# A change to a kernel

A Trainium2 kernel in raw Bass. Each change is traced through the code before it is run; then its result is given, and at the end why.

## The inputs

From the reference program:

~~~python
D_MODEL = 2048
BATCH = 1
SEQ = 256
DEPTH = 2
HEAD_DIM = 128
ROPE_THETA = 10000.0
NORM_EPS = 1e-6
A_HEADS = 8
A_WIDTH = A_HEADS * HEAD_DIM
DIL_CONFIGS = ((128, 1), (512, 4), (2048, 16))
B_HEADS = 4
B_VDIM = 2 * HEAD_DIM
B_WIDTH = B_HEADS * B_VDIM
Q_BLOCK = 128
C_HEADS = D_MODEL // HEAD_DIM
C_WIDTH = C_HEADS * HEAD_DIM
MOBA_BLOCK = 256
MOBA_TOPK = 3
MOBA_Q_CHUNK = 16
AB_IN = 3 * A_WIDTH + 3 * B_WIDTH + (A_WIDTH + B_WIDTH)
C_IN = 4 * C_WIDTH
N_AB = (DEPTH + 1) // 2
N_C = DEPTH // 2
DEPTH_2 = 1
GRID_W = 64
CTX_LEN = 256
EPS = 1e-6
D_SGU = D_MODEL // 4
SGU_HEADS = 4
SGU_HD = D_SGU // SGU_HEADS
SGU_CHUNK = 128
D_MLSTM = D_MODEL // 2
MLSTM_HEADS = 4
MLSTM_HD = D_MLSTM // MLSTM_HEADS
MLSTM_CHUNK = 128
QK_CONV = 3
D_POOL = D_MODEL // 4
POOL_WINDOWS = (2, 4, 8, 16)
POOL_GC = D_POOL // len(POOL_WINDOWS)
N_GATES = 2 * 2 * MLSTM_HEADS
OFF_U = 0
OFF_V = OFF_U + D_SGU
OFF_P = OFF_V + D_SGU
OFF_Q = OFF_P + D_POOL
OFF_O = OFF_Q + D_MLSTM
def setup_inputs(seed=0):
    out = dict(first_inputs(seed))
    for name, value in second_inputs(seed + 1).items():
        if name != "x":
            out[name + "_2"] = value
    return out
def setup_inputs(seed=0):
    import zlib
    import numpy as np
    out = dict(_drawn_inputs(seed))
    spreads = {}
    factors = {'norm_ab': 3.896,
     'subln_ab': 7.206,
     'norm_c': 8.0,
     'final_norm': 2.671,
     'ctx_2': 4.337,
     'c_ctx_2': 4.682,
     'ada_b_2': 2.958,
     'norm_mix_2': 4.111,
     'norm_ffn_2': 19.4,
     'sgu_norm_2': 8.0,
     'sgu_b_2': 4.645,
     'mlstm_norm_2': 41.325,
     'pool_scale_2': 3.379,
     'qk_conv_2': 3.021}
    for name, (base, spread) in spreads.items():
        noise = np.random.default_rng([zlib.crc32(name.encode()), seed]).standard_normal(out[name].shape)
        drawn = base * np.exp(spread * noise) if base else spread * noise
        out[name] = __import__('jax').numpy.asarray(drawn.astype(out[name].dtype))
    for name, factor in factors.items():
        out[name] = (out[name] * factor).astype(out[name].dtype)
    return out
~~~

## The kernel

This version passes the check below. Parts that the changes do not touch are left out, as marked.

~~~python
import math
from contextlib import ExitStack
import numpy as np
import concourse.bass as bass
from concourse import mybir
F32, F32R, BF16 = mybir.dt.float32, mybir.dt.float32r, mybir.dt.bfloat16
I32, U32 = mybir.dt.int32, mybir.dt.uint32
ALU, ACT, AX = mybir.AluOpType, mybir.ActivationFunctionType, mybir.AxisListType
P = 128
S = 256
T = S // P
D = 2048
# ... lines 13 to 25 left out
PH, PK, NK = 8, 16, 128
RING = 6
BATCH = 32
DIL = ((128, 1), (512, 4), (2048, 16))
def shape_constants():
# ... lines 31 to 37 left out
    eye = np.eye(P, dtype=np.float32)
# ... lines 39 to 63 left out
def kernel_body(nc, A, out):
    ctx = ExitStack()
    with ctx:
        BASE = 16512
        H_AT = BASE
        X_AT = H_AT + 65536
        XT_AT = X_AT + 16384
        RAW_AT = XT_AT + 32768
        WS_AT = RAW_AT + 32768
        C_AT = WS_AT + 32768
        cursor = [C_AT]
        def at(name, shape, offset, dt=F32):
            return nc.alloc_sbuf_tensor_at(name, shape, dt, offset=offset)
        def const(name, shape, dt=F32):
            t = at(name, shape, cursor[0], dt)
            size = int(np.prod(shape[1:])) * (2 if dt == BF16 else 4)
# ... lines 80 to 82 left out
        def sem(name):
            return ctx.enter_context(nc.semaphore(name))
# ... lines 85 to 94 left out
        eye = const("eye_sb", [P, P])
# ... lines 96 to 153 left out
        rows_of = [{n: at(f"row_c_{n}", [MH, 2, S], RAW_AT + 16384 + i * 2048) for i, n in enumerate(("i", "f", "b", "m", "a_true", "nm_true", "wk", "wp"))}]
        rows_of[0]["th"] = at("row_c_th", [MH, 2, S], rot_at)
        rows = {n: at(f"row_{n}", [MH, 2, S], XT_AT + 16384 + i * 2048) for i, n in enumerate(("i", "f", "b", "m", "a_true", "nm_true", "wk", "wp"))}
        rows["th"] = at("row_th", [MH, 2, S], WS_AT + 12480)
        rows_of.append(rows)
        v_one = at("v_one", [P, T, MH, MD + 1], WS_AT)
        v_weighed = [at(f"v_weighed{i}", [P, MD + 1], WS_AT + 8256 + i * 1056) for i in range(2)]
        from_state = [at(f"from_state{i}", [P, MD + 1], WS_AT + 10368 + i * 1056) for i in range(2)]
        num = [at(f"num{i}", [P, MD + 1], WS_AT + 12480 + i * 1056) for i in range(2)]
        e_arg = [at(f"e_arg{i}", [P, P], WS_AT + 14592 + i * 512) for i in range(2)]
        p_t = [at(f"p_t{i}", [P, P], WS_AT + 15616 + i * 512) for i in range(2)]
        conv = [at(f"conv{i}", [P, S], WS_AT + 8256 + i * 1024) for i in range(2)]
# ... lines 166 to 168 left out
        sgu_w = at("sgu_w_sb", [P, 4, P], WS_AT + 10368)
        windows = at("windows_sb", [P, T, 4, S], WS_AT)
        pooled = [at(f"pooled{i}", [P, S], XT_AT + i * 1024) for i in range(4)]
        pool_w = at("pool_w_sb", [P, 4, P], XT_AT + 4096)
        pool_g = at("pool_g", [P, 512], XT_AT + 6144)
        sgu_g = at("sgu_g", [P, 512], rot_at)
        mlstm_g = at("mlstm_g", [P, 1024], WS_AT + 18432)
        square_v = at("square_v", [P, 512], conv_c_at)
        square_y = [at(f"square_y{i}", [P, MD], WS_AT + 26880 + i * 1024) for i in range(2)]
        full = at("full", [P, K, S], first_const)
        diag = at("diag", [P, T, P], rot_at)
        junk = at("junk", [P, T, N], WS_AT + 28672)
        parts = at("parts", [P, T, 3, D], H_AT + 40960, BF16)
        rest = at("rest", [P, 2, 512], RAW_AT + 24576)
        hf_rows = nc.dram_tensor("hf_rows", (3, S, D), BF16, kind="Internal").ap()
        x_rows = nc.dram_tensor("x_rows", (S, D), F32, kind="Internal").ap()
        key_s = [at(f"key_s{t}", [P, 16, NK], H_AT + 8192 + t * 8192) for t in range(T)]
        key_tail = at("key_tail", [P, 4, NK], XT_AT)
        key_late = at("key_late", [P, 4, NK], XT_AT + 24576)
        pq_t = [at(f"pq_t{i}", [P, T, 4, P], H_AT + 24576 + i * 4096) for i in range(2)]
        less = [at(f"less{t}", [P, 4, NK], o) for t, o in ((0, WS_AT + 16384), (1, XT_AT + 26624))]
        cand = [at(f"cand{t}", [P, PH, 64], o) for t, o in ((0, WS_AT + 18432), (1, XT_AT + 2048))]
# ... lines 191 to 208 stand in the diff
        gate_t = const("gate_t", [P, S])
        side_t = [const(f"side_t{i}", [P, S]) for i in range(2)]
        count128 = const("count128_sb", [P, P])
        one_row = const("one_row", [P, BATCH], BF16)
# ... lines 213 to 221 left out
        u_ring = at("u_ring", [P, 4, D], WS_AT)
        u_more = at("u_more", [P, 2, D], X_AT)
        placed_w = [at(f"placed_w{t}", [P, NK, P], o) for t, o in ((0, H_AT), (1, XT_AT))]
        v_raw = [at(f"v_raw{i}", [P, D], o) for i, o in enumerate((WS_AT + 16384, WS_AT + 24576, first_const, first_const + 8192))]
# ... lines 226 to 229 left out
        xe = [at(f"xe{t}", [P, D], XT_AT + t * 8192) for t in range(T)]
        last_w = at("last_w", [P, D], XT_AT + 16384)
# ... lines 232 to 235 left out
        bank = ctx.enter_context(nc.psum_tensor("bank", [P, 8, 512], F32))
        x_landed = [sem(f"x_landed{i}") for i in range(4)]
        eye_landed, c_landed, const_landed, aux_landed = (sem(n) for n in ("eye_landed", "c_landed", "const_landed", "aux_landed"))
        w_landed = [sem(f"w_landed{i}") for i in range(RAW)]
        out_stored = sem("out_stored")
        passed, passed_pool = sem("passed"), sem("passed_pool")
        raw_used = sem("raw_used")
        hi_ready = sem("hi_ready")
        chunk_multiplied = sem("chunk_multiplied")
        ada_landed = [sem(f"ada_landed{i}") for i in range(2)]
        ada_used = sem("ada_used")
        evacuated = sem("evacuated")
        norm_step, act_step = sem("norm_step"), sem("act_step")
        blocks_turned, hi_written, lo_written = sem("blocks_turned"), sem("hi_written"), sem("lo_written")
        second_ready = sem("second_ready")
        roped, qk_turned, qk_copied, scored, shifted = sem("roped"), sem("qk_turned"), sem("qk_copied"), sem("scored"), sem("shifted")
        exped, weighed, p_turned, p_copied, mixed, mix_taken = (sem(n) for n in ("exped", "weighed", "p_turned", "p_copied", "mixed", "mix_taken"))
        names = """silu_done acc_summed row_taken gates_multiplied ml_a ml_row ml_exp conv_turned convolved conv_silu conv_scaled
# ... lines 254 to 256 left out
            rings_free half_spread halves_read placed one_hot weights_taken indices_copied values_high values_split values_multiplied vw_high vw_low gelued wg_ready idx_ready mix_squared mix_varied mix_rooted z_weighed y_turned y_high y_low row_summed rows_cleared bias_row_landed row_multiplied x_scaled mod_ready gates_added decays_spread coefs_taken k_turned cols_taken y_ready last_added last_squared last_root last_rooted out_scaled sgu_landed gates_copied gates_turned u_gated pool_taken ml_stated sgu_w_landed windows_landed mlstm_g_landed"""
        (silu_done, acc_summed, row_taken, gates_multiplied, ml_a, ml_row, ml_exp, conv_turned, convolved, conv_silu, conv_scaled,
         upd_weighed, upd_multiplied, upd_taken, ml_weighted, ml_scored, ml_taken, ml_mixed, ml_exponent, ml_exped, ml_scaled,
         mix_ready, mix_multiplied, mix_scaled, mix_gelu, mix_square, out_root, out_square, full_ready, part_copied, part_rest, part_low,
         back_turned, hf_stored, pq_copied, pq_turned, keys_copied, keys_kept, keys_scored, gate_shifted, gate_exped, chosen, chosen_turned,
         rings_free, half_spread, halves_read, placed, one_hot, weights_taken, indices_copied, values_high, values_split, values_multiplied, vw_high, vw_low, gelued, wg_ready, idx_ready, mix_squared, mix_varied, mix_rooted, z_weighed, y_turned, y_high, y_low, row_summed, rows_cleared, bias_row_landed, row_multiplied, x_scaled, mod_ready, gates_added, decays_spread, coefs_taken, k_turned, cols_taken, y_ready, last_added, last_squared, last_root, last_rooted, out_scaled, sgu_landed, gates_copied, gates_turned, u_gated, pool_taken, ml_stated, sgu_w_landed, windows_landed, mlstm_g_landed) = (sem(n) for n in names.split())
# ... lines 263 to 268 stand in the diff
        plan = {}
        chunks = tiles = 0
# ... lines 271 to 283 left out
        def wide(ap, shape):
            return ap.broadcast_to(shape)
# ... lines 286 to 302 left out
        def take_h(act, g, n, s):
            act.wait_ge(chunk_multiplied, PRE + g["c0"] * KC + K * (n + 1))
            act.sem_inc(passed, 1)
# ... lines 306 to 308 left out
        def gemm_act(act, g, take=False):
            def tile(n, s, before=take):
                for kk in range(K):
# ... lines 312 to 317 left out
                    act.activation(w_hi[:, kk % WS, :], raw[:, q % RAW, kk % KC, :], ACT.Copy).then_inc(hi_ready, 1)
            tile(0, 0, False)
            pairs_then_rest(act, g["n"], tile, 1)
            if take:
                take_h(act, g, g["n"] - 1, (g["n"] - 1) % 2)
                if g["n"] % 2:
                    act.sem_inc(evacuated, 1)
# ... lines 325 to 338 left out
        def gemm_dve(dve, g, take=None):
# ... lines 340 to 342 left out
            def step(n, s, before=True):
# ... lines 344 to 445 left out
        def split_hi_act(act, g, s):
# ... lines 447 to 450 left out
            act.activation(w_hi[:, s % WS, :], raw[:, q % RAW, s % KC, :], ACT.Copy).then_inc(hi_ready, 1)
# ... lines 452 to 502 left out
        def modulate(dve, i, v, k, to, last=True):
# ... lines 504 to 506 left out
            if to < 2 and k == 0:
                done = dve.tensor_scalar(o, ada_ring[:, i % 2, :], c_col[:, v, 0:1], None, ALU.mult)
            else:
                done = dve.scalar_tensor_tensor(o, ada_ring[:, i % 2, :], c_col[:, v, k:k + 1], o, ALU.mult, ALU.add)
            if last:
                done.then_inc(ada_used, 1)
        GROUPS = {
            "ab": [dict(kind="difference", q=3072, k=4096, v=5120, z=7168), dict(kind="difference", q=3584, k=4608, v=5632, z=7680),
                   dict(kind="dilated", q=0, k=1024, v=2048, z=6144), dict(kind="dilated", q=512, k=1536, v=2560, z=6656)],
            "c": [dict(kind="causal", q=512 * i, k=2048 + 512 * i, v=4096 + 512 * i, z=6144 + 512 * i) for i in range(4)],
        }
        LAYER = {n: dict(name=n, groups=GROUPS[n], into=plan[n + "_in"], out=plan[n + "_out"], p0=8 * i) for i, n in enumerate(("ab", "c"))}
        COLUMNS = ("z", "q", "k", "v")
        NEGATIVE = {"dilated": dil_neg, "difference": cau_neg, "causal": cau_neg}
# ... lines 521 to 524 left out
        LEAD = 5
        def pair(L, p):
            g = L["groups"][p // 2]
            return dict(kind=g["kind"], n=L["p0"] + p, tile=L["into"]["t0"] + 4 * (p // 2),
                        **{c: g[c] + 256 * (p % 2) for c in COLUMNS})
# ... lines 530 to 538 stand in the diff
            if s < 32:
                return (s - 28) // 2, 14 + s % 2
            return s // 16, s % 16
        def layer_sp(sp, L):
            g = L["into"]
            w = weights[g["name"]].rearrange("(q k p) n -> q p k n", k=KC, p=P)
            for n in range(16):
                at_ = L["groups"][n // 4][COLUMNS[n % 4]]
# ... lines 547 to 700 left out
        def pairs_pe(pe, L, s):
            for p in range(8):
                b = begins(L, p)
# ... lines 704 to 707 left out
                if s == b + 10 + later(L, p):
                    turn_p_pe(pe, L, p)
                if s == b + 13 + later(L, p):
                    mix_pe(pe, L, p)
                if s == turns_y(L, p):
                    turn_y_pe(pe, L, p)
        def pairs_act(act, L, s):
            for p in range(8):
                b = begins(L, p) + LEAD
# ... lines 717 to 720 left out
                if s == b + 10 + later(L, p):
                    copy_p_act(act, L, p)
                if s == b + 15 and L["groups"][p // 2]["kind"] == "difference":
                    square_act(act, L, p)
                if s == b + 17 and L["groups"][p // 2]["kind"] == "difference":
                    root_act(act, p)
                if s == turns_y(L, p) + LEAD:
                    y_high_act(act, L, p)
        def pairs_dve(dve, L, s):
            for p in range(8):
                b = begins(L, p) + LEAD
# ... lines 732 to 737 left out
                    shift_dve(dve, L, p)
                if s == b + 7:
# ... lines 740 to 746 stand in the diff
        def rope_dve(dve, L, p, c):
            pr = pair(L, p)
            src = h[:, :, pr[c]:pr[c] + 256].rearrange("p t (h d) -> p t h d", h=2)
            r = rot[:, :, :].rearrange("p t (h d) -> p t h d", h=2)
            cos = wide(rope_cos[:, :, :].unsqueeze(2), [P, T, 2, HD])
            sin = wide(rope_sin[:, :, :].unsqueeze(2), [P, T, 2, HD])
# ... lines 753 to 760 left out
        def turn_qk_pe(pe, L, p):
# ... lines 762 to 766 left out
            for i, c in enumerate("qk"):
                for hh in range(2):
                    for t in range(T):
                        last = pe.transpose(bank[:, 4 + i, (hh * T + t) * P:(hh * T + t + 1) * P],
                                            h[:, t, pr[c] + hh * HD:pr[c] + (hh + 1) * HD], eye[:, :])
            last.then_inc(qk_turned, 1)
        def copy_qk_act(act, L, p):
            act.wait_ge(qk_turned, PRE + pair(L, p)["n"] + 1)
            for i in range(2):
                last = act.activation(qk_t[i][:, :, :].rearrange("p h n -> p (h n)"), bank[:, 4 + i, :], ACT.Copy)
# ... lines 777 to 870 left out
        def weigh_z_pool(pool, i):
            if LAYER["ab"]["groups"][i]["kind"] == "difference":
# ... lines 873 to 875 left out
                pool.tensor_tensor(z, z, wide(subln[:, :].unsqueeze(1).unsqueeze(1), [P, T, 2, 256]), ALU.mult).then_inc(z_weighed, 1)
# ... lines 877 to 905 left out
        def y_high_act(act, L, p):
            pr = pair(L, p)
            act.wait_ge(y_turned, pr["n"] + 1)
            act.activation(h_r[:, :, pr["q"]:pr["q"] + 256], bank[:, 4, :].rearrange("p (t n) -> p t n", t=T), ACT.Copy).then_inc(y_high, 1)
# ... lines 910 to 956 left out
        def take_row_act(act, i):
            act.wait_ge(row_multiplied, i + 1)
            act.activation(m_row[i][:, :].rearrange("p (c n) -> p c n", c=4), bank[:, 4:8, :], ACT.Copy).then_inc(row_taken, 1)
# ... lines 960 to 968 left out
        def block_high_act(act, v, g, scale, shift, high):
# ... lines 970 to 977 left out
            act.activation(group(high, g), xg[:, g % 2, :].rearrange("p (k n) -> p k n", k=4), ACT.Copy).then_inc(hi_written, 1)
# ... lines 979 to 996 left out
        def normalise_one_act(act, u, t, src, to):
            act.wait_ge(norm_step, PRE + 3 * u + 3)
            act.activation(to[:, t, :], src[:, t, :], ACT.Copy, scale=small[:, 6 + t:7 + t]).then_inc(second_ready, 1)
# ... lines 1000 to 1032 left out
        def ctx_gemm_pe(pe):
            g = plan["ctx"]
            for s in range(4 * K):
# ... lines 1036 to 1042 left out
                if s == 28:
                    pe.wait_ge(row_taken, 1)
# ... lines 1045 to 1048 left out
        def ctx_gemm_act(act):
            g = plan["ctx"]
            for s in range(4 * K):
# ... lines 1052 to 1069 left out
                if s == 28:
                    act.activation(wg_parts[:, :, 0:16], wg[:, :, :], ACT.Copy).then_inc(wg_ready, 1)
# ... lines 1072 to 1079 left out
        def ctx_gemm_dve(dve):
            g = plan["ctx"]
            for s in range(4 * K):
# ... lines 1083 to 1090 left out
                if s in (8, 10):
                    t = (s - 8) // 2
                    done = dve.scalar_tensor_tensor(x[:, t, :], x[:, t, :], small[:, 6 + t:7 + t], row_w[:, :], ALU.mult, ALU.mult)
                    if t:
                        done.then_inc(x_scaled, 1)
# ... lines 1096 to 1142 left out
        def lat_gemm_act(act):
# ... lines 1144 to 1181 left out
            act.sem_inc(evacuated, 1)
# ... lines 1183 to 1243 left out
        def gates_act(act, u):
            act.wait_ge(gates_multiplied, u + 1)
            act.activation(gates_raw[:, :], bank[0:32, 4, 0:S], ACT.Copy).then_inc(gates_copied, 1)
# ... lines 1247 to 1260 left out
        def ctx_conv_act(act, i):
# ... lines 1262 to 1265 left out
            act.activation(conv_c[i % 2][:, :], bank[:, 4 + i % 4, 0:S], ACT.Copy, scale=conv_w[:, 8 + i, 1:2]).then_inc(conv_scaled, 1)
# ... lines 1267 to 1275 left out
        def ctx_cols_pe(pe, g):
            t, half = g // 2, g % 2
# ... lines 1278 to 1281 left out
        def ctx_cols_act(act, g):
            t, half = g // 2, g % 2
            act.wait_ge(k_turned, g + 1)
            act.activation(h[:, t, CTX_K + half * N:CTX_K + (half + 1) * N], bank[:, 4 + g, :], ACT.Copy, scale=MD ** -0.5).then_inc(cols_taken, 1)
# ... lines 1286 to 1296 left out
        def ctx_weigh_act(act, j):
# ... lines 1298 to 1304 left out
            act.activation(v_weighed_c[j % 2][:, MD:MD + 1], coef(0, d, t, hh), ACT.Copy).then_inc(upd_weighed, 1)
# ... lines 1306 to 1340 left out
        def ml_rows_dve(dve, u):
# ... lines 1342 to 1385 left out
            for d in range(2):
                step = -1 if d else 1
# ... lines 1388 to 1392 left out
            dve.tensor_tensor(decay_x[:, :, :], wide(m_from[:, :, :].rearrange("h d c -> h (d c)").unsqueeze(2), [MH, 4, MH]),
                              wide(eye[0:MH, 0:MH].unsqueeze(1), [MH, 4, MH]), ALU.mult).then_inc(decays_spread, 1)
# ... lines 1395 to 1405 left out
        def row_exps_act(act, u):
            rows = rows_of[u]
            act.wait_ge(ml_row, 3 * u + 3)
            for d in range(2):
                step = -1 if d else 1
# ... lines 1411 to 1416 left out
            for d in range(2):
                step = -1 if d else 1
# ... lines 1419 to 1446 left out
        def conv_act(act):
            blocks = conv_blocks()
            exps = row_exps_act(act, 1)
            for i in range(len(blocks) + 1):
                if i < len(blocks):
# ... lines 1452 to 1454 left out
                    act.activation(conv[i % 2][:, :], bank[:, 4 + i % 4, 0:S], ACT.Copy, scale=conv_w[:, b, 1:2]).then_inc(conv_scaled, 1)
# ... lines 1456 to 1467 left out
        def keys_cols_pe(pe, g):
            t, half = g // 2, g % 2
# ... lines 1470 to 1478 left out
        def keys_cols_act(act, g):
            t, half = g // 2, g % 2
            act.wait_ge(k_turned, 4 + g + 1)
            act.activation(h[:, t, K_AT + half * 512:K_AT + half * 512 + 512], bank[:, KEY_BANK[g], :], ACT.Copy, scale=MD ** -0.5).then_inc(cols_taken, 1)
# ... lines 1483 to 1556 left out
        def update_act(act, w0, ci):
            for j, (d, t, hh) in enumerate(units(ci)):
                if j >= 2:
                    act.wait_ge(upd_multiplied, w0 + j - 1)
                act.activation(v_weighed[j % 2][:, :], v_one[:, t, hh, :], ACT.Copy, scale=coef(0, d, t, hh)).then_inc(upd_weighed, 1)
# ... lines 1562 to 1613 left out
        def unit_act(act, ci):
# ... lines 1615 to 1620 left out
            for j in range(10):
                if j + 1 < 8:
                    exp(j + 1)
                if j < 8:
# ... lines 1625 to 1628 left out
                    act.activation(from_state[j % 2][:, :], bank[:, 6 + j % 2, 0:MD + 1], ACT.Copy, scale=coef(1, d, t, hh)).then_inc(ml_scaled, 1)
# ... lines 1630 to 1744 left out
        def mix_high_act(act, p):
            act.wait_ge(blocks_turned, PRE + NG * 4 + p + 1)
            act.activation(group(xt_hi, TURNS[p]), bank[:, TURN_BANK[p], :].rearrange("p (k n) -> p k n", k=4), ACT.Copy).then_inc(hi_written, 1)
# ... lines 1748 to 1856 left out
        def ffn_high_act(act, i):
# ... lines 1858 to 1862 left out
            act.activation(xt_hi[:, 2 * i:2 * i + 2, :], full[:, 2 * i:2 * i + 2, :], ACT.Copy).then_inc(hi_written, 1)
# ... lines 1864 to 1876 left out
        def part_high_act(act, g):
            t, c = part_columns(g)
            act.wait_ge(back_turned, g + 1)
            act.activation(parts[:, t, 0, c], bank[:, 6 + g % 2, :], ACT.Copy).then_inc(part_copied, 1)
# ... lines 1881 to 1884 left out
        def part_middle_act(act, g):
            t, c = part_columns(g)
            act.wait_ge(part_rest, g + 1)
            act.activation(parts[:, t, 1, c], rest[:, g % 2, :], ACT.Copy).then_inc(part_copied, 1)
# ... lines 1889 to 1923 left out
        def wq_act(act):
# ... lines 1925 to 1942 left out
                    store_parts_act(act)
                split_hi_act(act, WQ, s)
# ... lines 1945 to 1950 stand in the diff
            for s in range(4 * K):
                n, kk = s // K, s % K
# ... lines 1953 to 1968 left out
        def keys_turn_pe(pe, n):
# ... lines 1970 to 1972 left out
            for t in range(T):
                for j in range(4):
                    kk = 4 * n + j
                    last = pe.transpose(bank[:, 4 + t, j * P:(j + 1) * P], h[:, t, kk * P:(kk + 1) * P], eye[:, :])
                last.then_inc(pq_turned, 1)
        def copy_pq_act(act, n):
            for t in range(T):
                act.wait_ge(pq_turned, T * n + t + 1)
                act.activation(pq_t[n % 2][:, t, :, :], bank[:, 4 + t, :].rearrange("p (k n) -> p k n", k=4), ACT.Copy).then_inc(pq_copied, 1)
# ... lines 1982 to 1991 left out
        def copy_keys_act(act, n):
            for t in range(T):
                act.wait_ge(keys_scored, T * n + t + 1)
                act.activation(scores(n, t), bank[:, 4 + t, :].rearrange("p (k n) -> p k n", k=4), ACT.Copy).then_inc(keys_copied, 1)
        def keep_keys_act(act, n):
            act.drain()
            act.activation(key_late[:, :, :], scores(n, 1), ACT.Copy).then_inc(keys_kept, 1)
        def top16(dve, lists):
# ... lines 2000 to 2004 left out
            for values, left, best, where in lists:
# ... lines 2006 to 2010 left out
            for values, left, best, where in lists:
# ... lines 2012 to 2014 left out
            for values, left, best, where in lists:
                dve.max_index(where[:, 8:16], best[:, 8:16], left)
                yield
        def key_lists(dve, n, t, js, left):
            dve.wait_ge(keys_copied, T * n + t + 1)
            return top16(dve, [(scores(n, t)[:, j, :], left[:, j, :], top_v[:, t, 4 * n + j, :], top_i[:, t, 4 * n + j, :]) for j in js])
        def best_keys(dve, n, t, half):
            for _ in key_lists(dve, n, t, (2, 3) if half else (0, 1), less[0]):
                pass
        STAIRS = ((0, 0, 1, 16), (16, 1, 4, 8), (40, 4, 8, 4), (56, 8, 16, 1))
        def best_pairs(dve, t, heads):
            lists = top_v[:, t, :, :].rearrange("p (h i) k -> p h i k", i=2)
            hs = slice(heads[0], heads[-1] + 1)
            n = len(heads)
            for at_, a0, a1, nb in STAIRS:
                na = a1 - a0
                out = cand[t][:, hs, at_:at_ + na * nb]
                if na == 1:
                    dve.tensor_tensor(out, wide(lists[:, hs, 0, a0:a1], [P, n, nb]), lists[:, hs, 1, 0:nb], ALU.add)
                elif nb == 1:
                    dve.tensor_tensor(out, lists[:, hs, 0, a0:a1], wide(lists[:, hs, 1, 0:1], [P, n, na]), ALU.add)
                else:
                    dve.tensor_tensor(out.rearrange("p h (a b) -> p h a b", a=na), wide(lists[:, hs, 0, a0:a1].unsqueeze(3), [P, n, na, nb]),
# ... lines 2038 to 2046 stand in the diff
            for i in range(2):
                dve.tensor_scalar(code_s[t][:, i, :], spot, 3 - i, None, ALU.logical_shift_right)
# ... lines 2049 to 2061 left out
            dve.scalar_tensor_tensor(best_f[:, 0, :], f[:, 0, :], -48.0, f[:, 4, :], ALU.add, ALU.max)
            yield
            dve.drain()
            dve.tensor_scalar(f[:, 1, :], best_f[:, 0, :], 8.0, 8.0, ALU.mult, ALU.add)
            yield
            dve.tensor_scalar(f[:, 2, :], best_f[:, 0, :], 4.0, 24.0, ALU.mult, ALU.add)
            yield
            dve.drain()
            dve.scalar_tensor_tensor(f[:, 3, :], best_f[:, 0, :], 16.0, f[:, 1, :], ALU.mult, ALU.min)
            yield
            dve.scalar_tensor_tensor(f[:, 4, :], best_f[:, 0, :], 48.0, f[:, 2, :], ALU.add, ALU.min)
            yield
            dve.drain()
            dve.tensor_tensor(f[:, 5, :], f[:, 3, :], f[:, 4, :], ALU.min)
            yield
# ... lines 2077 to 2099 stand in the diff
            dve.drain().then_inc(gate_shifted, 1)
            yield
        def gate_dve(dve, t):
            g3 = gate_f[:, t, :].rearrange("p (h k) -> p h k", h=PH)
            dve.wait_ge(gate_exped, t + 1)
            dve.tensor_reduce(gate_s[:, 8 * t:8 * t + 8], g3, AX.X, ALU.add)
            dve.drain()
            dve.reciprocal(gate_s[:, 16 + 8 * t:24 + 8 * t], gate_s[:, 8 * t:8 * t + 8])
# ... lines 2108 to 2117 stand in the diff
                dve.tensor_copy(side_t[i][:, o], bank[:, 6 + t, (2 + i) * P:(3 + i) * P])
# ... lines 2119 to 2136 stand in the diff
            dve.wait_ge(keys_kept, 1)
            yield from top16(dve, [(key_late[:, j, :], less[1][:, j, :], top_v[:, 1, 4 * (last - 1) + j, :], top_i[:, 1, 4 * (last - 1) + j, :]) for j in range(4)])
            yield from key_lists(dve, last, 1, range(4), less[1])
            yield from best_pairs(dve, 1, range(4))
            yield from best_pairs(dve, 1, range(4, PH))
            yield from name_experts(dve, 1)
# ... lines 2143 to 2159 stand in the diff
            return 2 * PRE + 2 * n + 2
        def experts_pool(pool):
            pool.wait_ge(rings_free, 1)
# ... lines 2163 to 2169 stand in the diff
                                        bass.IndirectOffsetOnAxis(ap=idx[:, n:n + 1], axis=0)).then_inc(u_landed[n % RING], 16)
        def experts_sp(sp):
            sp.wait_ge(hf_stored, 48)
            sp.wait_ge(rings_free, 1)
            for g in range(S // BATCH):
                if g >= 2:
                    sp.wait_ge(half_spread, 2 * PRE + 2 * BATCH * (g - 1))
                for i in range(3):
                    sp.dma_start(row_ring[BATCH * i:BATCH * (i + 1), g % 2, :], hf_rows[i, BATCH * g:BATCH * (g + 1), :]).then_inc(rows_landed[g % 2], 16)
        def experts_pe(pe):
            def row(n):
                g, i = n // BATCH, n % BATCH
                if i == 0:
                    pe.wait_ge(rows_landed[g % 2], 48 * (g // 2 + 1))
                for hf in range(2):
                    pe.wait_ge(halves_read, 2 * PRE + 2 * n + hf - 1)
                    for b in range(2):
                        c = (2 * hf + b) * 512
                        last = pe.matmul(bank[:, 2 * hf + b, :], wide(one_row[0:3 * BATCH, i:i + 1], [3 * BATCH, P]),
                                         row_ring[0:3 * BATCH, g % 2, c:c + 512], start=True, stop=True)
# ... lines 2190 to 2194 left out
                pe.matmul(bank[:, 4 + n // 4 % 2, (n % 4) * P:(n % 4 + 1) * P], hot_side1[:, n % 4, :], hot_side0[:, n % 4, :],
                          start=True, stop=True).then_inc(placed, 1)
# ... lines 2197 to 2202 stand in the diff
                    row(n + 2)
                place(n)
        def experts_act(act):
            def take(g):
                act.wait_ge(placed, PRE + 4 * g + 4)
                t = 4 * g // P
                act.activation(placed_w[t][:, :, 4 * g - t * P:4 * g - t * P + 4], bank[:, 4 + g % 2, :].rearrange("p (j c) -> p c j", j=4),
                               ACT.Copy).then_inc(weights_taken, 1)
            def mark(n):
                at_ = slice(n, n + 1)
# ... lines 2213 to 2218 left out
            def weigh(n):
# ... lines 2220 to 2222 left out
                act.drain()
                act.activation(hot_side0[:, n % 4, :], hot_side0[:, n % 4, :], ACT.Copy, scale=act_out[:, j:j + 1]).then_inc(one_hot, 1)
# ... lines 2225 to 2230 stand in the diff
                    act.wait_ge(idx_ready, 2)
                if n + 1 < S:
# ... lines 2233 to 2237 left out
        def experts_dve(dve):
# ... lines 2239 to 2246 left out
            later = choose_later_dve(dve)
            for n in range(S):
                dot(n)
                if n < P:
                    next(later, None)
                    if n % 4 == 3:
                        next(later, None)
# ... lines 2254 to 2259 stand in the diff
                    take_choice_dve(dve, 1)
        LAST = [(0, 0), (1, 0), (2, 0), (0, 1), (3, 0), (1, 1), (2, 1), (3, 1)] + [(j, c) for c in (2, 3) for j in range(4)]
# ... lines 2262 to 2287 left out
        def values_high_act(act, s):
            j, c = LAST[s]
            act.wait_ge(values_multiplied, 2 * PRE + 4 * LAST_B + s - 3)
            act.activation(w_hi[:, s % 4, :], v_raw[j][:, c * N:(c + 1) * N], ACT.Copy).then_inc(values_high, 1)
        def values_act(act):
            def four(m, first):
                for j in range(4):
                    b = 4 * m + j
                    act.wait_ge(values_multiplied, 2 * PRE + 4 * b - 4)
                    act.sem_inc(passed, 1)
# ... lines 2298 to 2301 left out
                    for c in range(4):
                        act.wait_ge(values_multiplied, 2 * PRE + 4 * b + c - 3)
                        act.activation(w_hi[:, c, :], v_raw[j][:, c * N:(c + 1) * N], ACT.Copy).then_inc(values_high, 1)
# ... lines 2305 to 2316 left out
        def values_dve(dve):
            def four(m, first):
                for j in range(4):
                    b = 4 * m + j
                    dve.wait_ge(vw_high, PRE + b + 1)
                    dve.sem_inc(passed, 1)
# ... lines 2323 to 2361 left out
        def last_norm_act(act):
# ... lines 2363 to 2373 left out
            for hf in range(2):
                cols = slice(hf * 1024, (hf + 1) * 1024)
                act.activation(x[:, 0, cols], xe[0][:, cols], ACT.Copy, scale=small[:, 6:7]).then_inc(out_half, 1)
# ... lines 2377 to 2420 left out
        def pe_program(pe):
            pe.sem_inc(chunk_multiplied, PRE)
            for s_ in (blocks_turned, qk_turned, scored, p_turned, mixed, placed):
                pe.sem_inc(s_, PRE)
            for s_ in (half_spread, values_multiplied):
                pe.sem_inc(s_, 2 * PRE)
# ... lines 2427 to 2433 left out
            update_pe(pe, 16, 0)
            pe.wait_ge(upd_taken, 24)
# ... lines 2436 to 2441 stand in the diff
        def act_program(act):
            for s_ in (hi_ready, act_step, hi_written, qk_copied, exped, p_copied, gelued, weights_taken, values_high, vw_high):
                act.sem_inc(s_, PRE)
            act.dma_start(eye[:, :], A["eye"]).then_inc(eye_landed, 16)
# ... lines 2446 to 2451 left out
            unit_act(act, 0)
            update_act(act, 16, 0)
# ... lines 2454 to 2459 stand in the diff
            act.drain()
            values_act(act)
            last_norm_act(act)
        def dve_program(dve):
            dve.sem_inc(raw_used, RAW * KC)
            dve.sem_inc(halves_read, 2 * PRE)
            for s_ in (evacuated, norm_step, lo_written, roped, shifted, weighed, mix_taken, one_hot, values_split, vw_low, ada_used):
                dve.sem_inc(s_, PRE)
# ... lines 2468 to 2476 left out
            unit_dve(dve, 1)
            mix_gemm_dve(dve)
# ... lines 2479 to 2485 stand in the diff
        aux_ready, aux_summed, ctx_landed, keys_landed = (sem(n) for n in ("aux_ready", "aux_summed", "ctx_landed", "keys_landed"))
        @block.vector
# ... lines 2488 to 2546 left out
~~~

## The check

Each version is built for the chip and then run in the instruction-level simulator with its race detector on. The run must end, and the outputs must be finite and agree with the reference within bounds. A version can fail by a data race, a semaphore race, a deadlock, NaN or inf, wrong values, a read of memory that it has not written, or a refusal by the build. The simulator fills memory that was never written with NaN and refuses most reads of bytes that still belong to an earlier tile. The race detector takes semaphore waits and drains, with what follows from them, as order. Queue order serves between TensorE's matmuls and transposes, except in the row-tile case below; on another engine it does not order a compute instruction's write after an earlier compute instruction's read, whatever the distance. It also counts as data races, when nothing orders them, two engines on one PSUM bank and 32-partition quadrant, reads included; two matmuls from different row tiles of one tiling mode into one bank and quadrant; and two Pool instructions in which different Q7 cores both read or both write the same 16 partitions, the cores being counted from each operand's start partition. A wait on an engine's compute instruction covers its earlier compute instructions. Most reads of SBUF or PSUM bytes last written under another tensor's name are refused, padding included.

## Change 1, to the kernel above

~~~diff
--- before.py
+++ after.py
@@ -191,18 +191,20 @@
         less2 = [at(f"less2{t}", [P, PH, 64], o) for t, o in ((0, WS_AT + 26624), (1, XT_AT + 10240))]
         code_s = [at(f"code_s{t}", [P, 2, PH * PK], o, U32) for t, o in ((0, WS_AT + 20480), (1, XT_AT + 4096))]
         code_f = [at(f"code_f{t}", [P, 6, PH * PK], o) for t, o in ((0, WS_AT + 21504), (1, XT_AT + 5120))]
-        match = [at(f"match{t}", [P, PH * PK, 16], o) for t, o in ((0, WS_AT), (1, XT_AT + 16384))]
+        match = [at(f"match{t}", [P, 2 * PH, PK, 16], o, BF16) for t, o in ((0, WS_AT), (1, XT_AT + 16384))]
+        named = [at(f"named{t}", [P, 2 * PH, PK, 16], RAW_AT + t * 8192, BF16) for t in range(T)]
         top_v = at("top_v", [P, T, 16, 16], RAW_AT + 16384)
         top_i = at("top_i", [P, T, 16, 16], RAW_AT + 18432, U32)
         top_f = at("top_f", [P, T, 16, 16], RAW_AT + 20480)
         best_v = at("best_v", [P, T, PH, PK], RAW_AT + 22528)
         best_i = at("best_i", [P, T, PH, PK], RAW_AT + 23552, U32)
-        best_f = at("best_f", [P, 2, PH * PK], RAW_AT + 25600)
+        best_f = at("best_f", [P, 2, PH * PK], RAW_AT + 25600, BF16)
         side = at("side", [P, T, 2, PH * PK], RAW_AT + 26624)
         expert_f = at("expert_f", [P, T, PH * PK], RAW_AT + 28672)
         gate_f = at("gate_f", [P, T, PH * PK], RAW_AT + 29696)
         gate_s = at("gate_s", [P, 32], RAW_AT + 30720)
         count16 = at("count16_sb", [P, 16], RAW_AT + 30848)
+        count_a = at("count_a", [P, PK, 16], RAW_AT + 30976, BF16)
         keys = at("keys", [P, 2, NK], RAW_AT + 31744)
         cursor[0] = first_const
         idx = const("idx", [P, S], U32)
@@ -263,6 +265,7 @@
         rows_landed = [sem(f"rows_landed{i}") for i in range(2)]
         u_landed = [sem(f"u_landed{i}") for i in range(RING)]
         x_saved, x_back = sem("x_saved"), sem("x_back")
+        lists_cast, names_spread, experts_named, numbers_turned, numbers_ready = (sem(n) for n in ("lists_cast", "names_spread", "experts_named", "numbers_turned", "numbers_ready"))
         v_landed = [sem(f"v_landed{i}") for i in range(4)]
         out_weighed, out_rate, out_half = sem("out_weighed"), sem("out_rate"), sem("out_half")
         block = ctx.enter_context(nc.Block())
@@ -530,9 +533,9 @@
         def begins(L, p):
             return 64 * (p // 2) + 53 + (p % 2) * (20 if L["groups"][p // 2]["kind"] == "difference" else 14)
         def turns_y(L, p):
-            return begins(L, p) + (26 if L["groups"][p // 2]["kind"] == "difference" else 16)
+            return begins(L, p) + (26 if L["groups"][p // 2]["kind"] == "difference" else 17)
         def later(L, p):
-            return 2 if L["groups"][p // 2]["kind"] == "difference" else 0
+            return 2 if L["groups"][p // 2]["kind"] == "difference" else 1
         def out_slot(s):
             if s < 28:
                 return s // 14, s % 14
@@ -740,7 +743,7 @@
                     weigh_dve(dve, L, p)
                 if s == b + 16 and L["groups"][p // 2]["kind"] == "difference":
                     vary_dve(dve, p)
-                if s == turns_y(L, p) + LEAD - 3 - 3 * later(L, p) // 2:
+                if s == turns_y(L, p) + LEAD - 3 * later(L, p):
                     out_dve(dve, L, p)
                 if s == turns_y(L, p) + LEAD + 1:
                     y_low_dve(dve, L, p)
@@ -1945,6 +1948,8 @@
             take_h(act, WQ, WQ["n"] - 1, (WQ["n"] - 1) % 2)
             copy_pq_act(act, WQ["n"] - 1)
             copy_keys_act(act, WQ["n"] - 1)
+            act.activation(count_a[:, :, :], wide(count16[:, :].unsqueeze(2), [P, PK, 16]), ACT.Copy)
+            spread_names_act(act, 0, 0, 6, 1)
             keep_keys_act(act, WQ["n"] - 2)
             take_row_act(act, 1)
         def wq_dve(dve):
@@ -2038,9 +2043,20 @@
                                       wide(lists[:, hs, 1, 0:nb].unsqueeze(2), [P, n, na, nb]), ALU.add)
                 yield
             yield from top16(dve, [(cand[t][:, j, :], less2[t][:, i, :], best_v[:, t, j, :], best_i[:, t, j, :]) for i, j in enumerate(heads)])
+        def cast_lists_dve(dve, t, h0, h1):
+            js = slice(2 * h0, 2 * h1)
+            dve.drain()
+            dve.tensor_copy(top_f[:, t, js, :].rearrange("p j k -> p (j k)"), top_i[:, t, js, :].rearrange("p j k -> p (j k)")).then_inc(lists_cast, 1)
+        def spread_names_act(act, t, h0, h1, done):
+            act.wait_ge(lists_cast, done)
+            for i in range(2):
+                lists = top_f[:, t, :, :].rearrange("p (h i) a -> p h i a", i=2)[:, h0:h1, i, :]
+                last = act.activation(named[t][:, i * PH + h0:i * PH + h1], wide(lists.unsqueeze(3), [P, h1 - h0, 16, PK]), ACT.Copy)
+            last.then_inc(names_spread, 1)
         def name_experts(dve, t):
-            dve.tensor_copy(top_f[:, t, :, :].rearrange("p j k -> p (j k)"), top_i[:, t, :, :].rearrange("p j k -> p (j k)"))
-            yield
+            if t:
+                cast_lists_dve(dve, t, 0, PH)
+                yield
             dve.drain()
             spot = best_i[:, t, :, :].rearrange("p h k -> p (h k)")
             f = code_f[t]
@@ -2077,23 +2093,29 @@
             dve.drain()
             dve.tensor_tensor(best_f[:, 1, :], f[:, 0, :], f[:, 5, :], ALU.subtract)
             yield
-            for i in range(2):
+            m, spots = match[t], best_f[:, :, :].rearrange("p i (h k) -> p (i h) k", k=PK)
+            size = 4 if t else 2 * PH
+            pieces = [slice(g, g + size) for g in range(0, 2 * PH, size)]
+            dve.drain()
+            dve.wait_ge(names_spread, 1)
+            for gs in pieces:
+                dve.tensor_tensor(m[:, gs], wide(spots[:, gs, :].unsqueeze(2), [P, size, 16, PK]), wide(count_a[:, :, :].unsqueeze(1), [P, size, 16, PK]), ALU.is_equal)
+                yield
+            dve.drain()
+            dve.wait_ge(names_spread, 3 if t else 2)
+            for gs in pieces:
+                dve.tensor_tensor(m[:, gs], m[:, gs], named[t][:, gs], ALU.mult)
+                yield
+            for half in (8, 4, 2):
                 dve.drain()
-                dve.tensor_tensor(match[t][:, :, :], wide(best_f[:, i, :].unsqueeze(2), [P, PH * PK, 16]),
-                                  wide(count16[:, :].unsqueeze(1), [P, PH * PK, 16]), ALU.is_equal)
+                dve.tensor_tensor(m[:, :, 0:half, :], m[:, :, 0:half, :], m[:, :, half:2 * half, :], ALU.add)
                 yield
-                dve.drain()
-                step = 1 if t else PH
-                for j in range(0, PH, step):
-                    m = match[t][:, j * PK:(j + step) * PK, :].rearrange("p (h k) a -> p h k a", k=PK)
-                    named = top_f[:, t, :, :].rearrange("p (h i) a -> p h i a", i=2)[:, j:j + step, i, :]
-                    dve.tensor_tensor(m, m, wide(named.unsqueeze(2), [P, step, PK, 16]), ALU.mult)
-                    yield
-                dve.drain()
-                dve.tensor_reduce(side[:, t, i, :], match[t][:, :, :], AX.X, ALU.add)
-                yield
+            dve.drain()
+            dve.tensor_tensor(side[:, t, :, :].rearrange("p i (h k) -> p (i h) k", k=PK), m[:, :, 0, :], m[:, :, 1, :], ALU.add)
+            yield
             dve.drain()
             dve.scalar_tensor_tensor(expert_f[:, t, :], side[:, t, 0, :], float(NK), side[:, t, 1, :], ALU.mult, ALU.add)
+            dve.drain().then_inc(experts_named, 1)
             yield
             g3 = gate_f[:, t, :].rearrange("p (h k) -> p h k", h=PH)
             dve.tensor_tensor(g3, best_v[:, t, :, :], wide(best_v[:, t, :, 0:1], [P, PH, PK]), ALU.subtract)
@@ -2108,10 +2130,12 @@
             dve.drain()
             dve.tensor_tensor(g3, g3, wide(gate_s[:, 16 + 8 * t:24 + 8 * t].unsqueeze(2), [P, PH, PK]), ALU.mult)
             dve.drain().then_inc(chosen, 1)
+        def take_numbers_dve(dve, t):
+            dve.wait_ge(numbers_turned, t + 1)
+            dve.tensor_copy(idx[:, t * P:(t + 1) * P], bank[:, 6 + t, 0:P]).then_inc(numbers_ready, 1)
         def take_choice_dve(dve, t):
             o = slice(t * P, (t + 1) * P)
             dve.wait_ge(chosen_turned, t + 1)
-            dve.tensor_copy(idx[:, o], bank[:, 6 + t, 0:P])
             dve.tensor_copy(gate_t[:, o], bank[:, 6 + t, P:2 * P])
             dve.tensor_scalar(neg_gate_t[:, o], bank[:, 6 + t, P:2 * P], -1.0, None, ALU.mult)
             for i in range(2):
@@ -2119,18 +2143,22 @@
             dve.drain().then_inc(idx_ready, 1)
         def choose_dve(dve):
             last = WQ["n"] - 1
+            dve.tensor_tensor(one_row[:, :], eye[:, 0:BATCH], eye[:, BATCH:2 * BATCH], ALU.add)
+            dve.drain()
+            dve.tensor_tensor(one_row[:, :], one_row[:, :], eye[:, 2 * BATCH:3 * BATCH], ALU.add)
+            cast_lists_dve(dve, 0, 0, 6)
             for _ in best_pairs(dve, 0, range(6)):
                 pass
             for _ in key_lists(dve, last, 0, range(4), less[0]):
                 pass
+            cast_lists_dve(dve, 0, 6, PH)
             for _ in best_pairs(dve, 0, range(6, PH)):
                 pass
             for _ in name_experts(dve, 0):
                 pass
+            dve.sem_inc(rings_free, 1)
+            take_numbers_dve(dve, 0)
             gate_dve(dve, 0)
-            dve.tensor_tensor(one_row[:, :], eye[:, 0:BATCH], eye[:, BATCH:2 * BATCH], ALU.add)
-            dve.drain()
-            dve.tensor_tensor(one_row[:, :], one_row[:, :], eye[:, 2 * BATCH:3 * BATCH], ALU.add)
             take_choice_dve(dve, 0)
         def choose_later_dve(dve):
             last = WQ["n"] - 1
@@ -2143,17 +2171,19 @@
         def gate_exp_act(act, t):
             act.wait_ge(gate_shifted, t + 1)
             act.activation(gate_f[:, t, :], gate_f[:, t, :], ACT.Exp).then_inc(gate_exped, 1)
+        def numbers_turn_pe(pe, t):
+            pe.wait_ge(experts_named, t + 1)
+            if t == 0:
+                pe.wait_ge(row_taken, 2)
+            pe.transpose(bank[:, 6 + t, 0:P], expert_f[:, t, :], eye[:, :]).then_inc(numbers_turned, 1)
         def choose_turn_pe(pe, t):
             pe.wait_ge(chosen, t + 1)
-            if t == 0:
-                pe.wait_ge(row_taken, 2)
             b = bank[:, 6 + t, :]
-            pe.transpose(b[:, 0:P], expert_f[:, t, :], eye[:, :])
             pe.transpose(b[:, P:2 * P], gate_f[:, t, :], eye[:, :])
             for i in range(2):
                 last = pe.transpose(b[:, (2 + i) * P:(3 + i) * P], side[:, t, i, :], eye[:, :])
             last.then_inc(chosen_turned, 1)
-        GATE_AT, TURN_AT = 112, 120
+        NAMES_AT, GATE_AT, TURN_AT = 74, 100, 108
         def u_slot(n):
             return u_ring[:, n % RING, :] if n % RING < 4 else u_more[:, n % RING - 4, :]
         def read(n):
@@ -2163,7 +2193,7 @@
             pool.wait_ge(x_saved, 16)
             for n in range(S):
                 if n % P == 0:
-                    pool.wait_ge(idx_ready, n // P + 1)
+                    pool.wait_ge(numbers_ready, n // P + 1)
                 if n >= RING:
                     pool.wait_ge(halves_read, read(n - RING))
                 pool.indirect_dma_start(u_slot(n), None, A["peer_u_2"][0],
@@ -2197,6 +2227,8 @@
             row(0)
             row(1)
             for n in range(S):
+                if n == GATE_AT:
+                    numbers_turn_pe(pe, 1)
                 if n == TURN_AT:
                     choose_turn_pe(pe, 1)
                 if n + 2 < S:
@@ -2225,6 +2257,8 @@
             act.wait_ge(idx_ready, 1)
             mark(0)
             for n in range(S):
+                if n == NAMES_AT:
+                    spread_names_act(act, 1, 0, PH, 3)
                 if n == GATE_AT:
                     gate_exp_act(act, 1)
                 if n + 1 == P:
@@ -2254,6 +2288,8 @@
                 if n == GATE_AT - 1:
                     for _ in later:
                         raise AssertionError("the choice of the second half is still going on")
+                if n == GATE_AT + 3:
+                    take_numbers_dve(dve, 1)
                 if n == GATE_AT + 7:
                     gate_dve(dve, 1)
                 if n == TURN_AT + 7:
@@ -2436,6 +2472,7 @@
             unit_pe(pe, 1)
             mix_gemm_pe(pe)
             wq_pe(pe)
+            numbers_turn_pe(pe, 0)
             choose_turn_pe(pe, 0)
             experts_pe(pe)
             values_pe(pe)
@@ -2454,6 +2491,7 @@
             unit_act(act, 1)
             mix_gemm_act(act)
             wq_act(act)
+            spread_names_act(act, 0, 6, PH, 2)
             gate_exp_act(act, 0)
             act.wait_ge(keys_landed, 48)
             experts_act(act)
@@ -2479,7 +2517,6 @@
             ffn_rms_dve(dve)
             wq_dve(dve)
             choose_dve(dve)
-            dve.sem_inc(rings_free, 1)
             experts_dve(dve)
             values_dve(dve)
             last_norm_dve(dve)
~~~

### Trace

1. Hunks in order.
 - Buffers: `match` becomes BF16 [P,16,16,16]. New `named` sits at RAW_AT+0 and +8192. `best_f` becomes BF16. New `count_a` sits at RAW_AT+30976.
 - Five new semaphores.
 - `turns_y` and `later` for non-difference pairs go 16→17 and 0→1, with the `out_dve` step formula reworded.
 - `wq_act` gains the `count_a` write and `spread_names_act(0,0,6,1)`.
 - `name_experts` is rewritten, with casts split out.
 - `take_numbers_dve` and `numbers_turn_pe` are split from the choice, on banks 6 and 7.
 - `one_row` and `rings_free` move earlier. The Pool waits on `numbers_ready`.
 - GATE_AT, TURN_AT go from 112, 120 to 100, 108, and NAMES_AT is 74.

2. Space. `match` was 128·16·4 = 8192 bytes and is now 16·16·16·2 = 8192. `named` takes 8192 each, ending at RAW_AT+16384, where `top_v` begins. `count_a` takes 512, ending at 31488, below `keys` at 31744. `best_f` shrinks to 512. The printed neighbours do not overlap.

3. Values. `m` is indexed (i h), a, k. `spots` holds 0..15 per (i h), k, broadcast over a, and `count_a` is a, broadcast over k. `named[t][:, i*PH+h]` holds `top_f[h,i,a]` broadcast over k. The product keeps one name, and the halvings 8, 4, 2 and the final 1+1 sum over a. Names are at most 127 and spots at most 15, both exact in BF16. `side` stays F32. The in-place adds use identical output and first input, with a drain before each. Operands have at most three free dimensions, as the former `m` product had. There is no low-precision reduction left, only `tensor_tensor`.

4. Is `named[0]` fully written and ordered? The Scalar engine writes heads 0..5 for both i, then 6..7, giving `names_spread` 1 and 2. The product for t=0 waits for 2. For t=1 it waits for 3. The three spreads wait on `lists_cast` 1, 2, 3 in turn. The first cast covers lists 0..11 (key tiles 0..2), and the second comes after `key_lists(last, 0)`. Counts are monotone from one engine each.

5. Does `named[0]` overwrite raw chunks still being read? The write comes after `take_h` for the last tile, which waits for `chunk_multiplied`. The matmuls need the Vector engine's low parts, so the raw readers should be finished. Whether something else uses RAW_AT+8192 during the experts (left-out lines 213 to 221 and 226 to 229) cannot be read here.

6. `count_a` reads `count16` on the Scalar queue before its own `wait_ge(keys_landed, 48)`. Is the load ordered? `copy_keys_act` waited for `keys_scored`, produced by TensorE matmuls that need `keys`. If `count16` shares `keys_landed`, the order follows by that chain. The TensorE wait and the load itself are left out. The Vector engine's first read comes after `names_spread` 1, which covers the earlier `count_a` instruction.

7. `rings_free` earlier: what still lives in WS? `match[0]`, `less[0]`, `cand[0]`, `code_f[0]`, `code_s[0]` and `less2[0]` are Vector scratch, all finished before the `gate_shifted` drain that precedes the increment. The old position also implied `row_taken` 2. The new one waits for `names_spread` 2, issued after `take_row_act(act, 1)` on the Scalar queue, so that is still implied. `gate_dve` uses only RAW buffers. `one_row` is written before `rings_free`, and TensorE reads it after `rows_landed`, which depends on `rings_free`. This closes.

8. Banks 6 and 7. The Vector engine reads bank 6 in `take_numbers_dve(0)`, and TensorE next writes bank 6 in `choose_turn_pe(0)` after `chosen` 1. That increment is on a drain in `gate_dve`, later on the Vector queue, so there is no collision. The first write of bank 6 waits for `row_taken` 2. For t=1 the write is at n=100, the read at 103, `chosen` 2 at 107, and the next write at 108. `place` uses banks 4 and 5, rows use 0..3. The Pool reads `idx` after `numbers_ready` 1 or 2.

9. Generator budget. The calls of `next` through n=99 are 100+25 = 125. If `top16` yields five times per list, 16 lists give 80, the stairs 8, and the cast 1, so the cast falls on call 89. The printed part of `name_experts` gives 7, then 4+4+3+1 = 12, then 2. With a handful of left-out yields, the total is about 116 to 118. Compared with before, eight yields are gone (20 became 12). The exhaustion check at n=99 should hold.

10. Deadlock in the loop. The cast falls at Vector n=71 (calls 90). Scalar n=74 waits for `lists_cast` 3, which needs only Vector trip 71. The product wait for `names_spread` 3 falls near n=87 and needs Scalar trip 74. TensorE at n=100 waits for `experts_named` 2 at Vector n about 93, whose rows were issued up to 101. Vector n=103 waits for TensorE n=100. Scalar n=100 waits for `gate_shifted` 2, before Vector n=99. Vector n=107 needs Scalar n=100, and TensorE n=108 needs Vector n=107 with row 109 issued. Vector n=115 needs TensorE n=108. The Pool at 128 needs `numbers_ready` 2, given at 103. No cycle.

11. Does the Scalar wait for `lists_cast` 1 inside `wq_act` block the Vector engine? The first cast comes before `best_pairs`, and the earlier key copies are already issued. `keep_keys_act` and `take_row_act` come later, and the Vector engine needs them through `names_spread` 2, `numbers_turned` and `keys_kept`. No cycle.

12. Pair schedule. For difference pairs the out step is 26+5−6 = 25, as before with 26+5−3−3. For others it is 17+5−3 = 19 after 18. TensorE turn_p moves 10→11, mix 13→14, turn_y 16→17; every dependent step moves by one, so gaps inside a pair hold. Pair 7 starts at 259, `y_low` falls at 282, and the output chunk with k=14 is step 284. Pair 6 starts at 245 with `y_low` at 268, level with output chunk 12; the Vector engine runs ahead, so that is reachable. Bank 4 with the next pair, 14 steps on, depends on steps left out (704 to 707, 717 to 720).

13. Weighing. The riskiest new accesses are the Scalar read of `count16`, ordered by the `keys_scored` chain if the load shares that semaphore, and `named[1]` in RAW during the experts. The earlier `rings_free` is closed by `names_spread` 2 and the drain. A race is the likeliest failure if an unprinted placement clashes; the printed lines point to a pass.

Verdict before the run: it passes the check (chance of passing: 73 in 100).

### Result

The version passed the check. It also gave the right result on a Trainium2 chip.

## Why change 1 passed

A near version failed with a data race:

~~~text
RaceCondition: Single-core race (core 0)
READ(one_row_207) without proper synchronization with prior op WRITE(one_row_207) which is DVE instruction #2276, but this READ is only synchronized with DVE instructions through #2274.
Prior Instruction I-4488 : DVE TensorTensor out=[dt.bfloat16@one_row_207_set:[[32, 128], [1, 32]]] in=[dt.bfloat16@one_row_207_set:[[32, 128], [1, 32]], dt.float32@eye_sb_59_set+64:[[128, 128], [1, 32]]] op=AluOpType.add 
[cut]
~~~

From that version to this one:

~~~diff
--- before.py
+++ after.py
@@ -2144,4 +2144,7 @@
         def choose_dve(dve):
             last = WQ["n"] - 1
+            dve.tensor_tensor(one_row[:, :], eye[:, 0:BATCH], eye[:, BATCH:2 * BATCH], ALU.add)
+            dve.drain()
+            dve.tensor_tensor(one_row[:, :], one_row[:, :], eye[:, 2 * BATCH:3 * BATCH], ALU.add)
             cast_lists_dve(dve, 0, 0, 6)
             for _ in best_pairs(dve, 0, range(6)):
@@ -2157,7 +2160,4 @@
             take_numbers_dve(dve, 0)
             gate_dve(dve, 0)
-            dve.tensor_tensor(one_row[:, :], eye[:, 0:BATCH], eye[:, BATCH:2 * BATCH], ALU.add)
-            dve.drain()
-            dve.tensor_tensor(one_row[:, :], one_row[:, :], eye[:, 2 * BATCH:3 * BATCH], ALU.add)
             take_choice_dve(dve, 0)
         def choose_later_dve(dve):
~~~

The riskiest move is `dve.sem_inc(rings_free, 1)`, which moves from between `choose_dve(dve)` and `experts_dve(dve)` in the Vector program into `choose_dve`, ahead of `take_numbers_dve(dve, 0)`.

TensorE reads `one_row` in `row(0)`. Before the change, `rings_free` came after `take_choice_dve(dve, 0)`, whose last line is `dve.drain().then_inc(idx_ready, 1)`. The chain `rings_free` → `experts_sp` → `rows_landed` → TensorE therefore covered both adds into `one_row`.

The near version kept those adds after `gate_dve(dve, 0)` but raised `rings_free` before them. TensorE's last tie to the Vector engine was then likely the wait on `chosen` in `choose_turn_pe`, raised at the end of `gate_dve`. The message fits: the write is DVE #2276, the read is ordered only through #2274. It prints the write I-4488, the add with `eye_sb_59_set+64`, which is the second add. The reading instruction is cut off and is likely the `one_row` operand of the row matmul.

Here both adds open `choose_dve`. The drain in `cast_lists_dve` and the later drains, `gate_shifted`'s among them, stand between them and `rings_free` and `chosen`.

The rule comes from the check's text and the message: a wait on a compute instruction or a drain covers the signalling engine's earlier compute instructions, never later ones.

The trace in hindsight. Step 7 decided it: "`one_row` is written before `rings_free`, and TensorE reads it after `rows_landed`" is the order the near version lacked. Step 13 names `rings_free` but not `one_row`. 

Step 5 (other users of RAW), step 6 (which semaphore `count16`'s load raises), step 9 ("five times per list" and the left-out yields) and step 12 (output chunk steps, bank 4) rested on left-out lines or a guess. The pass settles them for the simulator: the assertion at n = 99 did not fire and no race was reported. Recounted, the 125 calls and 20 yields becoming 12 hold; the cast at call 89 in trip 71 follows if `top16` yields five times per list.

To carry over. When a semaphore increment is moved earlier, list every read and write between its new and old place (for a `sem_inc`, from the last drain ahead of its new place) and what the waits between them cover, and check that each conflicting access behind that semaphore (a reader or writer of what was written, a writer of what was read, another engine on the same PSUM bank and quadrant) has another wait covering the listed one, or that the listed one moved ahead too, for a `sem_inc` with a drain between the two.
